# A change to a kernel

A Trainium2 kernel in raw Bass. Each change is traced through the code before it is run; then its result is given, and at the end why.

## The inputs

From the reference program:

~~~python
D_MODEL = 2048
BATCH = 1
SEQ = 256
DEPTH = 2
GRID_W = 64
N_MEM = 256
EPS = 1e-6
RW_HEADS = 16
RW_HEAD = 64
RW_WIDTH = RW_HEADS * RW_HEAD
W_LORA = 64
A_LORA = 64
V_LORA = 32
G_LORA = 160
RW_GN_EPS = 64e-5
AT_HEADS = 16
AT_KV_HEADS = 4
AT_HEAD = 64
AT_Q = AT_HEADS * AT_HEAD
AT_KV = AT_KV_HEADS * AT_HEAD
Q_BLOCK = 128
ROPE_THETA = 10000.0
X_HEADS = 4
X_HEAD = 128
X_WIDTH = X_HEADS * X_HEAD
D_FF = -(-8 * D_MODEL // (3 * 256)) * 256
RW_COLS = 3 * RW_WIDTH + 2 * W_LORA + 2 * A_LORA + G_LORA
AT_COLS = AT_Q + 2 * AT_KV
GATE_COLS = 2 * D_MODEL
IN_COLS = RW_COLS + AT_COLS + GATE_COLS
kernel_name = "bidir_rwkv7_axial_gqa_hybrid"
~~~

The reference program's inputs, by name, type and shape:

~~~text
x: float32 [1, 256, 2048]
mem: float32 [1, 256, 2048]
n_mix_pre: float32 [2, 2048]
n_mix_post: float32 [2, 2048]
n_x_pre: float32 [2, 2048]
n_x_post: float32 [2, 2048]
n_ffn_pre: float32 [2, 2048]
n_ffn_post: float32 [2, 2048]
n_mem: float32 [2, 2048]
w_in: float32 [2, 2048, 9120]
rw_mu_prev: float32 [2, 3488]
rw_mu_next: float32 [2, 3488]
rw_w0: float32 [2, 2, 1024]
rw_w_up: float32 [2, 2, 64, 1024]
rw_a0: float32 [2, 2, 1024]
rw_a_up: float32 [2, 2, 64, 1024]
rw_g_up: float32 [2, 160, 1024]
rw_v0: float32 [1, 1024]
rw_v_down: float32 [1, 1024, 32]
rw_v_up: float32 [1, 32, 1024]
rw_k_k: float32 [2, 1024]
rw_k_a: float32 [2, 1024]
rw_r_k: float32 [2, 16, 64]
rw_ln_w: float32 [2, 1024]
rw_ln_b: float32 [2, 1024]
w_rw_out: float32 [2, 1024, 2048]
at_q_norm: float32 [2, 64]
at_k_norm: float32 [2, 64]
w_at_out: float32 [2, 1024, 2048]
w_o: float32 [2, 2048, 2048]
x_wq: float32 [2, 2048, 512]
x_wkv: float32 [2, 2048, 1024]
x_wo: float32 [2, 512, 2048]
ffn_wg: float32 [2, 2048, 5632]
ffn_wu: float32 [2, 2048, 5632]
ffn_wd: float32 [2, 5632, 2048]
~~~

## The kernel

This version passes the check below. Parts that the changes do not touch are left out, as marked.

~~~python
from contextlib import ExitStack, contextmanager
import numpy as np
# ... lines 3 to 8 stand in the diff
P = 128
D_MODEL, SEQ, DEPTH, N_MEM = 2048, 256, 2, 256
GRID_W = 64
EPS = 1e-6
RW_HEADS, HEAD = 16, 64
RW_WIDTH = RW_HEADS * HEAD
W_LORA = A_LORA = 64
V_LORA, G_LORA = 32, 160
# ... lines 17 to 20 left out
X_HEADS, X_HEAD = 4, 128
X_WIDTH = X_HEADS * X_HEAD
D_FF = -(-8 * D_MODEL // (3 * 256)) * 256
LORA_COLS = 2 * W_LORA + 2 * A_LORA + G_LORA
RW_COLS = 3 * RW_WIDTH + LORA_COLS
AT_COLS = AT_Q + 2 * AT_KV
DECAY = float(np.exp(-0.5))
# ... lines 28 to 35 stand in the diff
CHUNK = 64
NCH = SEQ // CHUNK
FF_PARTS = (16, 16, 12)
LORA_W = (P, P, P, LORA_COLS - 3 * P)
# ... lines 40 to 88 left out
    tok = np.arange(SEQ)
# ... lines 90 to 95 left out
class Tally:
    def __init__(self, sem, scale=1):
        self.sem, self.count, self.loop, self.scale = sem, 0, None, scale
    def at(self, back=0):
        n = (self.count - back) * self.scale
        return n if self.loop is None else self.loop[0] * (self.loop[1] * self.scale) + n
    def next(self, n=1):
        self.count += n
        return self.at()
class Banks:
    def __init__(self, tally, drained):
        self.tally, self.drained = tally, drained
# ... lines 108 to 115 left out
def repeat(eng, times, per):
    start = {t: t.count for t in per}
    with eng.Fori(0, times) as i:
        for t, n in per.items():
            t.loop = (i, n)
        yield i
        for t, n in per.items():
            assert t.count - start[t] == n, (t.sem, t.count - start[t], n)
    for t, n in per.items():
        t.loop = None
        t.count = start[t] + times * n
def encoder_kernel(nc, a, out):
    with ExitStack() as ctx:
        def sb(name, shape):
# ... lines 130 to 146 stand in the diff
        cols = sb("cols", [P, DEPTH, N_COLS])
        cols_mix = sb("cols_mix", [P, DEPTH, 28])
        cols_ka = sb("cols_ka", [P, DEPTH, PAIRS])
        vdown = sb("vdown", [P, PAIRS, V_LORA])
        stat = sb("stat", [P, 64])
# ... lines 152 to 158 stand in the diff
            v = arena[:, off:off + n]
            if len(shape) == 1:
                return v
            return v.rearrange(f"p ({' '.join(names)}) -> p {' '.join(names)}", **dict(zip(names, shape)))
# ... lines 163 to 174 left out
        x_y = view(11776, X_HEADS, SEQ)
# ... lines 176 to 185 left out
        OFF = {32: view(13312, 2, NCH, P),
# ... lines 187 to 218 left out
        Uc = sb("Uc", [P, 2, HEAD])
        St = sb("St", [P, 2, HEAD])
# ... lines 221 to 227 stand in the diff
        work = psum[:, 4:8, :]
        gate_acc = psum[:, 6:8, :]
# ... lines 230 to 244 left out
        s_mem_free = sem("tok_buf_free_for_mem")
        s_gain = sem("gain_row_landed")
        s_gain_free = sem("gain_row_free")
        s_lw = sem("lora_weights_landed")
# ... lines 249 to 254 stand in the diff
        s_gate = sem("gate_unit_emptied")
        s_x_idle = sem("x_idle_from_vector")
        s_x_saved = sem("x_saved_in_dram")
        s_x_back = sem("x_back_in_place")
        s_rows_free = sem("unit_rows_transposed")
# ... lines 260 to 268 left out
        s_for_pe = sem("vector_result_for_tensor")
        s_for_act = sem("vector_result_for_scalar")
        s_from_act = sem("scalar_result_for_vector")
        s_out = sem("output_stored")
        w_in = a["w_in"]
# ... lines 274 to 280 stand in the diff
        def _(sp):
            slab = Tally(s_used)
            sp.dma_start(const[:, :], a["shape_constants"]).then_inc(s_const, 16)
            sp.dma_start(x, a["x"].rearrange("b (t p) d -> p (b t) d", p=P)).then_inc(s_x, 16)
            def load(src, note=False):
                slot = slab.count % RING
                if slab.count >= RING:
                    sp.wait_ge(s_used, slab.at(RING - 1))
                    if note:
                        sp.sem_inc(s_asked, 1)
                slab.next()
                for dst, part in src(ring[:, slot]):
# ... lines 293 to 353 stand in the diff
            sp.dma_start(out.rearrange("b (t p) d -> p (b t) d", p=P), x).then_inc(s_x, 16)
            sp.wait_ge(s_x, 32)
        @block.gpsimd
        def _(pool):
# ... lines 358 to 435 left out
                    pool.dma_start(gain_row, a[name][l].partition_broadcast(P)).then_inc(s_gain, 16)
# ... lines 437 to 442 stand in the diff
            gate = Tally(s_gate)
            gate.next()
            full = Tally(s_full)
            for_pe = Tally(s_for_pe)
            lw = Tally(s_lw, 16)
            scan = Banks(Tally(s_sfull), s_sdrained)
# ... lines 449 to 487 stand in the diff
            def fill(products, aligned=False):
                b = full.count % 4
                if full.count >= 4:
                    pe.wait_ge(s_drained, full.at(3))
                last = products(work[:, b, :])
                n = 1 + (-(full.count + 1) % 4 if aligned else 0)
                last.then_inc(s_full, n)
                full.next(n)
                return full.at()
            def have(n):
                pe.wait_ge(s_drained, n)
            def transpose_unit(ub, tiles, lag, aligned=False):
                pe.wait_ge(s_emptied, emptied.at(lag))
                for b0 in range(0, len(tiles), 2):
                    def go(bank):
                        for j, w in enumerate(tiles[b0:b0 + 2]):
                            for tok in range(TOK):
                                c0 = (b0 + j) * P
                                last = nc.tensor.transpose(bank[0:w, j * SEQ + tok * P:j * SEQ + (tok + 1) * P],
                                                           rows[:, ub, tok, c0:c0 + w], ident)
                        return last
                    fill(go, aligned and b0 + 2 >= len(tiles))
            def transpose_tok(n_src=TOK):
                for tok in range(TOK):
                    pe.wait_ge(s_for_pe, for_pe.next())
                    for g in range(KD // 4):
                        def go(bank):
                            for j in range(4):
# ... lines 516 to 524 stand in the diff
                pe.wait_ge(s_sdrained[b], free)
# ... lines 526 to 548 left out
            for l in range(DEPTH):
                for g in range(2):
                    n = GROUP_ROWS[g]
# ... lines 552 to 569 stand in the diff
                    fill(lambda bank: nc.tensor.matmul(bank, head_ones, sq_tmp, start=True, stop=True))
                    pe.wait_ge(s_for_pe, for_pe.next())
# ... lines 572 to 593 left out
                if l:
                    pe.wait_ge(s_for_pe, for_pe.next())
                    def low(bank):
                        for j in range(PAIRS):
                            last = nc.tensor.matmul(bank[0:V_LORA, 0:SEQ], vdown[:, j, :], v_all[:, j, :],
                                                    start=j == 0, stop=j == PAIRS - 1)
                        return last
# ... lines 601 to 607 stand in the diff
                        for _ in range(n):
                            next(beside, None)
                    pe.wait_ge(s_lw, lw.next(7 if l else 6))
# ... lines 611 to 737 left out
                    def y_turn(bank):
                        for c2 in range(NCH // 2):
                            two_chunks = Yc[:, 2 * c2:2 * c2 + 2, :].rearrange("p c n -> p (c n)")
                            last = nc.tensor.transpose(bank[:, c2 * P:(c2 + 1) * P], two_chunks, ident)
# ... lines 742 to 761 stand in the diff
                    def go(bank):
# ... lines 763 to 768 left out
                for b2 in range(2):
                    def go(bank):
                        for j in range(2):
                            for st in range(2):
                                b = 2 * b2 + j
# ... lines 774 to 802 stand in the diff
                    rows_free.next()
                act.wait_ge(s_used, slab.next(nslab))
                nc.scalar.activation(rows[:, ub, :, 0:width], acc[:, ub, :, 0:width], ACT.Copy).then_inc(s_emptied, 1)
# ... lines 806 to 845 left out
            scan = Banks(Tally(s_sfull), s_sdrained)
            act_bank = [0]
            act.sem_inc(s_gate, 1)
            for l in range(DEPTH):
                act.wait_ge(s_mem, 16 * (l + 1))
# ... lines 851 to 868 stand in the diff
                    exps(HEAD ** -0.5)
                act.wait_ge(s_for_act, for_act.next())
# ... lines 871 to 874 left out
                nc.scalar.activation(lora_in[0:32, 2, 1, :], low_in[0:32, 3, :], ACT.Sigmoid).then_inc(s_from_act, 1)
# ... lines 876 to 882 stand in the diff
                        nc.scalar.activation(tmp2[:, :], tmp2[:, :], ACT.Sigmoid)
                    nc.scalar.activation(sig, sig, ACT.Sigmoid).then_inc(s_from_act, 1)
# ... lines 885 to 923 left out
                    for n in range(NCH):
                        bank = sbank()
                        sdrain(nc.scalar.activation(Wc[:, :, :].rearrange("p d n -> p (d n)"), bank[:, 0:P], ACT.Copy))
                        skip(3 if n < NCH - 1 else 2)
                    root(stat[:, 8:12])
# ... lines 929 to 969 stand in the diff
            for_pe = Tally(s_for_pe)
            for_act = Tally(s_for_act)
            from_act = Tally(s_from_act)
            gain = Tally(s_gain, 16)
            scan = Banks(Tally(s_sfull), s_sdrained)
# ... lines 975 to 980 left out
            def own(ins):
                ins.then_inc(s_dve, 1)
                dve.wait_ge(s_dve, step.next())
# ... lines 984 to 989 left out
            def act_result():
                dve.wait_ge(s_from_act, from_act.next())
            def bank():
                b = full.count % 4
                dve.wait_ge(s_full, full.next())
                return work[:, b, :]
            def drain(ins, n=1, wait=False, aligned=False):
                if aligned:
                    pad = -full.count % 4
                    full.next(pad)
                    n += pad
                ins.then_inc(s_drained, n)
                drained.next(n)
                if wait:
                    dve.wait_ge(s_drained, drained.at())
# ... lines 1005 to 1014 left out
            def skipped():
                b, free = scan.now()
                scan.tally.next()
# ... lines 1018 to 1023 stand in the diff
                act_result()
                act_result()
# ... lines 1026 to 1032 left out
            def turned_rows(gains=None):
                for tok in range(TOK):
                    for g in range(KD // 4):
# ... lines 1036 to 1044 stand in the diff
                    dve.wait_ge(s_x_back, 16 * (l + 1))
# ... lines 1046 to 1049 left out
            def nudge_act():
                dve.sem_inc(s_for_act, 1)
                for_act.next()
# ... lines 1053 to 1076 left out
            for l in range(DEPTH):
                dve.sem_inc(s_mem_free, 1)
                dve.wait_ge(s_mem, 16 * (l + 1))
# ... lines 1080 to 1087 stand in the diff
                        V.tensor_copy(memk[:, 2 * b:2 * b + 1, :], src[:, 0:1, :]).then_inc(s_rows_free, 1)
                        drain(V.tensor_copy(memk[:, 2 * b + 1:2 * b + 2, :], src[:, 1:2, :]))
# ... lines 1090 to 1097 left out
                def shifted(src, t, w, mix, prev, nxt):
                    dst = t
# ... lines 1100 to 1107 stand in the diff
                                k = u * 4 + b * 2 + j
                                zt = streams[:, 0:5:2, k * SEQ:(k + 1) * SEQ]
# ... lines 1110 to 1112 left out
                                ins = shifted(src[:, j * SEQ:(j + 1) * SEQ], zt[:, i, :], P, mx[:, bass.ts(i, 1)], pv[:, bass.ts(i, 1)], nx[:, bass.ts(i, 1)])
                                if j:
# ... lines 1115 to 1120 stand in the diff
                        k = 24 + 2 * b + j
                        w = LORA_W[2 * b + j]
                        ins = shifted(src[0:w, j * SEQ:(j + 1) * SEQ], low_in[0:w, k - 24, :], w, cols_mix[0:w, l, k:k + 1],
                                      col(l, "rw_mu_prev", k)[0:w], col(l, "rw_mu_next", k)[0:w])
                        if j:
                            drain(ins, wait=True)
# ... lines 1127 to 1132 stand in the diff
                        if b or u == 2:
                            V.tensor_copy(dst[:, 0:1, :], src[:, 0:SEQ].rearrange("p (j n) -> p j n", j=1)).then_inc(s_rows_free, 1)
                            drain(V.tensor_copy(dst[:, 1:2, :], src[:, SEQ:2 * SEQ].rearrange("p (j n) -> p j n", j=1)), wait=True, aligned=u == 2)
# ... lines 1136 to 1141 stand in the diff
                    to_pe(V.tensor_tensor(flat(sq_tmp), qi, qi, ALU.mult))
                    src = bank()
                    ins = V.tensor_scalar(flat(rt_tmp), src, 1.0 / HEAD, EPS, ALU.mult, ALU.add)
# ... lines 1145 to 1181 left out
                with repeat(dve, PAIRS, {scan.tally: PER_PAIR, for_pe: 4, for_act: 5, from_act: 3, step: N_STEP[l]}) as i:
# ... lines 1183 to 1331 left out
                    while scan.tally.count - start < PER_PAIR:
                        b, read = scan.now()
# ... lines 1334 to 1350 stand in the diff
                dve.sem_inc(s_x_idle, 1)
                for tok in range(TOK):
# ... lines 1353 to 1362 stand in the diff
                        V.tensor_copy(x_q[:, 2:3, :], src[:, 0:1, :]).then_inc(s_rows_free, 1)
                        drain(V.tensor_copy(x_q[:, 3:4, :], src[:, 1:2, :]), aligned=True)
                    else:
                        drain(V.tensor_copy(x_q[:, 0:2, :], src))
# ... lines 1367 to 1373 stand in the diff
                turned_rows(colv(l, "n_ffn_pre", KD))
# ... lines 1375 to 1406 stand in the diff
    return l * UNITS + n
# ... lines 1408 to 1427 left out
~~~

## The check

Each version is built for the chip and then run in the instruction-level simulator with its race detector on. The run must end, and the outputs must be finite and agree with the reference within bounds. A version can fail by a data race, a semaphore race, a deadlock, NaN or inf, wrong values, a read of memory that it has not written, or a refusal by the build. The simulator fills memory that was never written with NaN and refuses most reads of bytes that still belong to an earlier tile.

## Change 1, to the kernel above

~~~diff
--- before.py
+++ after.py
@@ -3,6 +3,7 @@
 import concourse.bass as bass
 from concourse import mybir
 F32 = mybir.dt.float32
+F32R = mybir.dt.float32r
 ALU = mybir.AluOpType
 ACT = mybir.ActivationFunctionType
 AX_X = mybir.AxisListType.X
@@ -28,8 +29,8 @@
 TOK = SEQ // P
 KD = D_MODEL // P
 UNIT = 512
-SLAB_K = 2
-RING = 4
+RING = 8
+AHEAD = 6
 PAIRS = RW_HEADS // 2
 SCAN_BANKS = 6
 PER_PAIR = 54
@@ -130,17 +131,23 @@
             return ctx.enter_context(nc.sbuf_tensor("sb_" + name, shape, F32))
         def sem(name):
             return ctx.enter_context(nc.semaphore(name))
+        with ExitStack() as places:
+            ring_parts, opT_parts, arena_parts, streams_parts, y_at_parts = (
+                places.enter_context(nc.sbuf_tensor(f"sb_{name}_parts", shape, F32R))
+                for name, shape in (("ring", [P, RING, UNIT]), ("opT", [P, KD, SEQ]), ("arena", [P, 14336]),
+                                    ("streams", [P, 5, D_MODEL]), ("y_at", [P, PAIRS, SEQ])))
+        ring = sb("ring", [P, RING, UNIT])
+        opT = sb("opT", [P, KD, SEQ])
+        arena = sb("arena", [P, 14336])
         streams = sb("streams", [P, 5, D_MODEL])
+        y_at = sb("y_at", [P, PAIRS, SEQ])
         x = streams[:, 1:5:2, :]
         tok_buf = sb("tok_buf", [P, TOK, D_MODEL])
-        opT = sb("opT", [P, KD, SEQ])
-        ring = sb("ring", [P, RING, SLAB_K, UNIT])
         rows = sb("rows", [P, 2, TOK, UNIT])
         r_all, k_all, v_all = (streams[:, b, :].rearrange("p (i n) -> p i n", i=PAIRS) for b in (0, 2, 4))
         y_rw = r_all
         low_in = sb("low_in", [P, 4, SEQ])
         v_first = sb("v_first", [P, PAIRS, SEQ])
-        y_at = sb("y_at", [P, PAIRS, SEQ])
         memk = sb("memk", [P, X_HEADS, N_MEM])
         memv = sb("memv", [P, TOK, X_WIDTH])
         const = sb("const", [P, N_CONST])
@@ -152,7 +159,6 @@
         lora_w = sb("lora_w", [P, 4, P])
         lora_in = sb("lora_in", [P, 3, 2, SEQ])
         v_low = lora_in[32:32 + V_LORA, 2, 1, :]
-        arena = sb("arena", [P, 14336])
         def view(off, *shape):
             n = int(np.prod(shape))
             names = "abcd"[:len(shape)]
@@ -221,7 +227,25 @@
         prow = view(0, DEPTH, 2, P)
         junk = view(0, D_MODEL)
         gain_row = view(2048, D_MODEL)
-        hidT = view(4096, 16, SEQ)
+        tiles8 = lambda t: t.rearrange("p (k n) -> p k n", n=SEQ)
+        ring_high = arena_parts[:, 4096:8192].rearrange("p (s n) -> p s n", s=RING)
+        ring_high_f32 = ring_high.bitcast(F32)
+        op_high = tiles8(arena_parts[:, 8192:12288])
+        op_high_f32 = op_high.bitcast(F32)
+        xy_low = tiles8(arena_parts[:, 11776:12800])
+        hid_high = [tiles8(streams_parts[:, 0, :]), tiles8(streams_parts[:, 2, :])]
+        hid_high_f32 = [t.bitcast(F32) for t in hid_high]
+        hid_low = [tiles8(streams_parts[:, 4, :]), y_at_parts[:, :, :]]
+        def operand(k):
+            return op_high[:, k, :], opT_parts[:, k, :]
+        def y_rw_operand(k):
+            return op_high[:, k, :], tiles8(streams_parts[:, 0, :])[:, k, :]
+        def y_at_operand(k):
+            return op_high[:, PAIRS + k, :], y_at_parts[:, k, :]
+        def x_y_operand(k):
+            return op_high[:, k, :], xy_low[:, k, :]
+        def hidden(k):
+            return hid_high[k // 8][:, k % 8, :], hid_low[k // 8][:, k % 8, :]
         psum = ctx.enter_context(nc.psum_tensor("psum", [P, 8, 512], F32))
         gates = streams[:, 1:5, :].rearrange("p (t b) d -> p t (b d)", t=TOK).rearrange("p t (u n) -> p u t n", n=UNIT)
         acc = psum[:, 0:4, :].rearrange("p (u t) n -> p u t n", t=TOK)
@@ -249,6 +273,9 @@
         s_lw_free = sem("lora_weights_free")
         s_land = [sem(f"slab_landed{i}") for i in range(RING)]
         s_used = sem("slab_used")
+        s_high = sem("slab_high_part_ready")
+        s_split = sem("slab_split")
+        s_operand = sem("operand_split")
         s_asked = sem("branch_weights_asked_for")
         s_emptied = sem("unit_emptied")
         s_branch = sem("branch_unit_emptied")
@@ -274,7 +301,7 @@
         C_LORA, C_Q = 3 * RW_WIDTH, RW_COLS
         C_KV, C_G = RW_COLS + AT_Q, RW_COLS + AT_COLS
         def slabs_of(w2d, ncols):
-            return w2d.rearrange("(s t p) (u n) -> u s p t n", t=SLAB_K, p=P, n=ncols)
+            return w2d.rearrange("(s p) (u n) -> u s p n", p=P, n=ncols)
         rows_landed = Tally(s_rows, 16)
         block = ctx.enter_context(nc.Block())
         @block.sync
@@ -293,61 +320,61 @@
                     sp.dma_start(dst, part).then_inc(s_land[slot], 32 // len(src(ring[:, slot])))
             def whole(part):
                 w = part.shape[-1]
-                return lambda r: [(r[:, :, 0:w], part)]
+                return lambda r: [(r[:, 0:w], part)]
             for l in range(DEPTH):
                 mem_w = slabs_of(a["x_wkv"][l], UNIT)
                 for u in range(2):
-                    for s in range(8):
+                    for s in range(16):
                         load(whole(mem_w[u, s]))
                 rkv = slabs_of(w_in[l][:, 0:3 * RW_WIDTH], UNIT)
-                with repeat(sp, 3, {slab: 16}) as i:
+                with repeat(sp, 3, {slab: 32}) as i:
                     for j in range(2):
-                        v = rkv.rearrange("(i j) s p t n -> j i s p t n", j=2)[j]
-                        for s in range(8):
+                        v = rkv.rearrange("(i j) s p n -> j i s p n", j=2)[j]
+                        for s in range(16):
                             load(whole(v[i, s]))
-                lora = slabs_of(w_in[l][:, C_LORA:C_LORA + LORA_COLS], LORA_COLS)
-                for s in range(8):
+                lora = slabs_of(w_in[l][:, C_LORA:C_LORA + UNIT], UNIT)
+                for s in range(16):
                     load(whole(lora[0, s]))
                 qkv = slabs_of(w_in[l][:, C_Q:C_Q + AT_COLS], UNIT)
                 for u in range(3):
-                    for s in range(8):
+                    for s in range(16):
                         load(whole(qkv[u, s]))
                 gate_w = slabs_of(w_in[l][:, C_G:C_G + 2 * D_MODEL], UNIT)
                 wr, wa = slabs_of(a["w_rw_out"][l], UNIT), slabs_of(a["w_at_out"][l], UNIT)
-                with repeat(sp, PAIRS, {slab: 8}) as i:
+                with repeat(sp, PAIRS, {slab: 16}) as i:
+                    for s in range(16):
+                        load(whole(gate_w[i, s]))
+                with repeat(sp, 4, {slab: 16}) as i:
                     for s in range(8):
-                        load(whole(gate_w[i, s]))
-                with repeat(sp, 4, {slab: 8}) as i:
-                    for s in range(4):
                         load(whole(wr[i, s]), note=s == 0)
-                    for s in range(4):
+                    for s in range(8):
                         load(whole(wa[i, s]))
                 wo = slabs_of(a["w_o"][l], UNIT)
-                with repeat(sp, 4, {slab: 8}) as i:
-                    for s in range(8):
+                with repeat(sp, 4, {slab: 16}) as i:
+                    for s in range(16):
                         load(whole(wo[i, s]))
                 xq = slabs_of(a["x_wq"][l], UNIT)
-                for s in range(8):
+                for s in range(16):
                     load(whole(xq[0, s]))
                 xo = slabs_of(a["x_wo"][l], UNIT)
                 for u in range(4):
-                    for s in range(2):
+                    for s in range(4):
                         load(whole(xo[u, s]))
                 wg, wu = slabs_of(a["ffn_wg"][l], 256), slabs_of(a["ffn_wu"][l], 256)
                 t0 = 0
                 for tiles in FF_PARTS:
                     n = tiles // 2
-                    g_v = wg[t0 // 2:t0 // 2 + n].rearrange("(i j) s p t n -> j i s p t n", j=2)
-                    u_v = wu[t0 // 2:t0 // 2 + n].rearrange("(i j) s p t n -> j i s p t n", j=2)
-                    with repeat(sp, n // 2, {slab: 16}) as i:
+                    g_v = wg[t0 // 2:t0 // 2 + n].rearrange("(i j) s p n -> j i s p n", j=2)
+                    u_v = wu[t0 // 2:t0 // 2 + n].rearrange("(i j) s p n -> j i s p n", j=2)
+                    with repeat(sp, n // 2, {slab: 32}) as i:
                         for j in range(2):
-                            for s in range(8):
-                                load(lambda r, j=j, s=s: [(r[:, :, 0:256], g_v[j][i, s]), (r[:, :, 256:512], u_v[j][i, s])])
+                            for s in range(16):
+                                load(lambda r, j=j, s=s: [(r[:, 0:256], g_v[j][i, s]), (r[:, 256:512], u_v[j][i, s])])
                     wd = slabs_of(a["ffn_wd"][l][t0 * P:(t0 + tiles) * P, :], UNIT)
-                    wd_v = wd.rearrange("(i j) s p t n -> j i s p t n", j=2)
-                    with repeat(sp, 2, {slab: tiles}) as i:
+                    wd_v = wd.rearrange("(i j) s p n -> j i s p n", j=2)
+                    with repeat(sp, 2, {slab: 2 * tiles}) as i:
                         for j in range(2):
-                            for s in range(tiles // 2):
+                            for s in range(tiles):
                                 load(whole(wd_v[j][i, s]))
                     t0 += tiles
             sp.wait_ge(s_out, 1)
@@ -437,6 +464,8 @@
         @block.tensor
         def _(pe):
             slab = Tally(s_used)
+            split = Tally(s_split)
+            ready = Tally(s_operand)
             emptied = Tally(s_emptied)
             branch = Tally(s_branch)
             branch.next(2)
@@ -449,39 +478,38 @@
             scan_before, scan_last, scan_start = None, [None], [0]
             from_act = Tally(s_act_pe)
             from_pool = Tally(s_pool)
-            def unit(ub, nslab, operand, k0=0, width=UNIT, wait=True, between=None):
+            def unit(ub, nslab, operand, width=UNIT, wait=True, between=None):
                 if wait:
                     if emptied.count >= 2:
                         pe.wait_ge(s_emptied, emptied.at(1))
                     emptied.next()
-                for s in range(nslab):
-                    slot, use = slab.count % RING, slab.count // RING + 1
-                    val = 32 * use if slab.loop is None else slab.loop[0] * (slab.loop[1] // RING * 32) + 32 * use
+                for k in range(nslab):
+                    slot = slab.count % RING
                     slab.next()
-                    pe.wait_ge(s_land[slot], val)
-                    for t in range(SLAB_K):
-                        for tok in range(TOK):
-                            k = SLAB_K * s + t
-                            last = nc.tensor.matmul(acc[:, ub, tok, 0:width], operand[:, k0 + k, tok * P:(tok + 1) * P],
-                                                    ring[:, slot, t, 0:width], start=k == 0, stop=k == SLAB_K * nslab - 1)
+                    pe.wait_ge(s_split, split.next())
+                    high, low = operand(k)
+                    w_high, w_low = ring_high[:, slot, 0:width], ring_parts[:, slot, 0:width]
+                    for tok in range(TOK):
+                        c = slice(tok * P, (tok + 1) * P)
+                        nc.tensor.matmul(acc[:, ub, tok, 0:width], high[:, c], w_high, start=k == 0, stop=False)
+                        nc.tensor.matmul(acc[:, ub, tok, 0:width], high[:, c], w_low, start=False, stop=False)
+                        last = nc.tensor.matmul(acc[:, ub, tok, 0:width], low[:, c], w_high, start=False, stop=k == nslab - 1)
                     last.then_inc(s_used, 1)
-                    if between and s == nslab // 2 - 1:
+                    if between and k == nslab // 2 - 1:
                         between()
             def gate_unit():
                 pe.wait_ge(s_gate, gate.at())
                 gate.next()
-                for s in range(8):
+                for k in range(KD):
                     slot, use = slab.count % RING, slab.count // RING + 1
                     pe.wait_ge(s_land[slot], slab.loop[0] * (slab.loop[1] // RING * 32) + 32 * use)
                     slab.next()
-                    for t in range(SLAB_K):
-                        for tok in range(TOK):
-                            k = SLAB_K * s + t
-                            last = nc.tensor.matmul(gate_acc[:, tok, :], opT[:, k, tok * P:(tok + 1) * P], ring[:, slot, t, :],
-                                                    start=k == 0, stop=k == KD - 1)
-                            if (t, tok) == (SLAB_K - 1, TOK - 1):
-                                last.then_inc(s_used, 1)
-                            yield
+                    for tok in range(TOK):
+                        last = nc.tensor.matmul(gate_acc[:, tok, :], opT[:, k, tok * P:(tok + 1) * P], ring[:, slot, :],
+                                                start=k == 0, stop=k == KD - 1)
+                        if tok == TOK - 1:
+                            last.then_inc(s_used, 1)
+                        yield
             def settle():
                 if emptied.count:
                     pe.wait_ge(s_emptied, emptied.at())
@@ -516,9 +544,9 @@
                                 k = 4 * g + j
                                 last = nc.tensor.transpose(bank[:, j * P:(j + 1) * P], tok_buf[:, tok, k * P:(k + 1) * P], ident)
                             return last
-                        n = fill(go)
-                have(n)
+                        fill(go)
                 settle()
+                pe.wait_ge(s_operand, ready.next())
             def sfill(products, pad=0):
                 nonlocal scan_before
                 b, free = scan.now()
@@ -552,18 +580,18 @@
                     fill(lambda bank: nc.tensor.transpose(bank[:, 0:n], prow[0:n, l, g, :], ident[0:n, 0:n]))
             for l in range(DEPTH):
                 transpose_tok()
-                unit(0, 8, opT)
-                unit(1, 8, opT)
+                unit(0, 16, operand)
+                unit(1, 16, operand)
                 transpose_unit(0, [P] * 4, 1)
                 transpose_tok()
-                with repeat(pe, 3, {slab: 16, emptied: 2, full: 4}):
-                    unit(0, 8, opT)
-                    unit(1, 8, opT, between=lambda: transpose_unit(0, [P] * 4, 1))
+                with repeat(pe, 3, {slab: 32, split: 32, emptied: 2, full: 4}):
+                    unit(0, 16, operand)
+                    unit(1, 16, operand, between=lambda: transpose_unit(0, [P] * 4, 1))
                     transpose_unit(1, [P] * 4, 0)
-                unit(0, 8, opT, width=LORA_COLS)
-                unit(1, 8, opT, between=lambda: transpose_unit(0, LORA_W, 1))
-                unit(0, 8, opT, between=lambda: transpose_unit(1, [P] * 4, 1))
-                unit(1, 8, opT, between=lambda: transpose_unit(0, [P] * 4, 1))
+                unit(0, 16, operand, width=LORA_COLS)
+                unit(1, 16, operand, between=lambda: transpose_unit(0, LORA_W, 1))
+                unit(0, 16, operand, between=lambda: transpose_unit(1, [P] * 4, 1))
+                unit(1, 16, operand, between=lambda: transpose_unit(0, [P] * 4, 1))
                 transpose_unit(1, [P] * 2, 0, aligned=True)
                 with repeat(pe, 5, {full: 4, for_pe: 2}):
                     pe.wait_ge(s_for_pe, for_pe.next())
@@ -601,7 +629,7 @@
                     fill(low, aligned=True)
                 pe.wait_ge(s_for_pe, for_pe.next())
                 settle()
-                with repeat(pe, PAIRS, {scan.tally: PER_PAIR, for_pe: 4, from_act: 1, from_pool: 1, slab: 8, gate: 1, lw: 7 if l else 6}):
+                with repeat(pe, PAIRS, {scan.tally: PER_PAIR, for_pe: 4, from_act: 1, from_pool: 1, slab: 16, gate: 1, lw: 7 if l else 6}):
                     scan_start[0] = scan.tally.count
                     beside = gate_unit()
                     def step(n=1):
@@ -742,20 +770,20 @@
                         return last
                     sfill(y_turn, pad=PER_PAIR)
                 pe.wait_ge(s_gate, gate.at())
-                pe.wait_ge(s_for_pe, for_pe.next())
-                with repeat(pe, 4, {slab: 8, branch: 2}):
+                pe.wait_ge(s_operand, ready.next())
+                with repeat(pe, 4, {slab: 16, split: 16, branch: 2}):
                     pe.wait_ge(s_branch, branch.at(1))
-                    unit(0, 4, y_rw, wait=False)
+                    unit(0, 8, y_rw_operand, wait=False)
                     pe.wait_ge(s_branch, branch.at())
-                    unit(1, 4, y_at, wait=False)
+                    unit(1, 8, y_at_operand, wait=False)
                     branch.next(2)
                 pe.wait_ge(s_branch, branch.at())
                 transpose_tok()
-                with repeat(pe, 2, {slab: 16, emptied: 2}):
-                    unit(0, 8, opT)
-                    unit(1, 8, opT)
+                with repeat(pe, 2, {slab: 32, split: 32, emptied: 2}):
+                    unit(0, 16, operand)
+                    unit(1, 16, operand)
                 transpose_tok()
-                unit(0, 8, opT)
+                unit(0, 16, operand)
                 transpose_unit(0, [P] * 4, 0, aligned=True)
                 have(full.at())
                 for b in range(X_HEADS):
@@ -774,29 +802,45 @@
                                 last = nc.tensor.matmul(bank[:, j * SEQ:(j + 1) * SEQ], memv[:, st, b * X_HEAD:(b + 1) * X_HEAD],
                                                         probT[:, b, st * SEQ:(st + 1) * SEQ], start=st == 0, stop=st == 1)
                         return last
-                    n = fill(go, aligned=b2 == 1)
-                have(n)
-                unit(1, 2, x_y)
+                    fill(go, aligned=b2 == 1)
+                pe.wait_ge(s_operand, ready.next())
+                unit(1, 4, x_y_operand)
                 for u in range(1, 4):
-                    unit((u + 1) % 2, 2, x_y)
+                    unit((u + 1) % 2, 4, x_y_operand)
                 transpose_tok()
                 ub = 1
                 for tiles in FF_PARTS:
                     settle()
-                    with repeat(pe, tiles // 4, {slab: 16, emptied: 2, full: 4}):
-                        unit(1, 8, opT)
-                        unit(0, 8, opT, between=lambda: transpose_unit(1, [P] * 2, 1))
-                        transpose_unit(0, [P] * 2, 0, aligned=True)
+                    for half in range(0, tiles, 8):
+                        with repeat(pe, min(8, tiles - half) // 4, {slab: 32, split: 32, emptied: 2, full: 4}):
+                            unit(1, 16, operand)
+                            unit(0, 16, operand, between=lambda: transpose_unit(1, [P] * 2, 1))
+                            transpose_unit(0, [P] * 2, 0, aligned=True)
                     have(full.at())
-                    with repeat(pe, 2, {slab: tiles, emptied: 2}):
-                        unit(1, tiles // 2, hidT)
-                        unit(0, tiles // 2, hidT)
+                    with repeat(pe, 2, {slab: 2 * tiles, split: 2 * tiles, emptied: 2}):
+                        unit(1, tiles, hidden)
+                        unit(0, tiles, hidden)
         @block.scalar
         def _(act):
             slab = Tally(s_used)
+            to_split = Tally(None)
             for_act = Tally(s_for_act)
             rows_free = Tally(s_rows_free)
-            def unit_rows(ub, nslab, width=UNIT, turned=True):
+            def high(n):
+                for _ in range(n):
+                    slot, use = to_split.count % RING, to_split.count // RING + 1
+                    loop = to_split.loop
+                    act.wait_ge(s_land[slot], 32 * use if loop is None else loop[0] * (loop[1] // RING * 32) + 32 * use)
+                    nc.scalar.activation(ring_high[:, slot, :], ring[:, slot, :], ACT.Copy).then_inc(s_high, 1)
+                    to_split.next()
+            def operand_high():
+                for tok in range(TOK):
+                    c = slice(tok * P, (tok + 1) * P)
+                    act.wait_ge(s_for_act, for_act.next())
+                    nc.scalar.activation(op_high[:, :, c], opT[:, :, c], ACT.Copy).then_inc(s_from_act, 1)
+                    from_act.next()
+            def unit_rows(ub, nslab, width=UNIT, turned=True, split=None):
+                high(nslab if split is None else split)
                 if rows_free.count >= 2:
                     act.wait_ge(s_rows_free, rows_free.at(1))
                 if turned:
@@ -851,18 +895,22 @@
                 if l == 0:
                     act.wait_ge(s_x, 16)
                 act.wait_ge(s_for_act, for_act.next())
+                if l == 0:
+                    high(AHEAD)
                 rms(tok_buf)
-                unit_rows(0, 8)
-                unit_rows(1, 8, turned=False)
+                operand_high()
+                unit_rows(0, 16)
+                unit_rows(1, 16, turned=False)
                 act.wait_ge(s_for_act, for_act.next())
                 rms(x)
-                with repeat(act, 3, {slab: 16, rows_free: 2}):
-                    unit_rows(0, 8)
-                    unit_rows(1, 8)
-                unit_rows(0, 8, LORA_COLS)
-                unit_rows(1, 8)
-                unit_rows(0, 8)
-                unit_rows(1, 8)
+                operand_high()
+                with repeat(act, 3, {slab: 32, to_split: 32, rows_free: 2}):
+                    unit_rows(0, 16)
+                    unit_rows(1, 16)
+                unit_rows(0, 16, LORA_COLS)
+                unit_rows(1, 16)
+                unit_rows(0, 16)
+                unit_rows(1, 16, split=16 - AHEAD)
                 with repeat(act, 5, {for_act: 1, from_act: 1}):
                     root(rt_tmp)
                 with repeat(act, AT_KV_HEADS, {for_act: 1, from_act: 1}):
@@ -876,7 +924,7 @@
                 from_act.next()
                 if l:
                     act.wait_ge(s_x_saved, 16 * l)
-                with repeat(act, PAIRS, {scan.tally: PER_PAIR, for_act: 5, from_act: 3, slab: 8}) as i:
+                with repeat(act, PAIRS, {scan.tally: PER_PAIR, for_act: 5, from_act: 3, slab: 16}) as i:
                     start = scan.tally.count
                     act.wait_ge(s_for_act, for_act.next())
                     if l:
@@ -929,41 +977,64 @@
                     bank = sbank()
                     turned_pairs(tmp[:, :].rearrange("p (c k n) -> p c k n", k=2, n=CHUNK), bank)
                     skip(PER_PAIR - (scan.tally.count - start))
-                    act.wait_ge(s_used, slab.next(8))
+                    act.wait_ge(s_used, slab.next(16))
                     act.wait_ge(s_for_act, for_act.next())
                     nc.scalar.activation(gates[:, i], gate_acc, ACT.Sigmoid).then_inc(s_gate, 1)
-                slab.next(4 * 8)
+                nc.scalar.activation(op_high[:, 0:PAIRS, :], y_rw, ACT.Copy)
+                nc.scalar.activation(op_high[:, PAIRS:2 * PAIRS, :], y_at[:, :, :], ACT.Copy).then_inc(s_from_act, 1)
+                from_act.next()
+                to_split.next(PAIRS * 16)
+                high(AHEAD)
+                with repeat(act, 4, {slab: 16, to_split: 16}):
+                    high(16)
+                    slab.next(16)
                 def product(n, nslab, ubs):
                     for j in range(n):
+                        high(nslab)
                         act.wait_ge(s_used, slab.next(nslab))
                         nc.scalar.activation(tok_buf[:, :, j * UNIT:(j + 1) * UNIT], acc[:, ubs[j]], ACT.Copy).then_inc(s_emptied, 1)
-                product(4, 8, (0, 1, 0, 1))
+                operand_high()
+                product(4, 16, (0, 1, 0, 1))
                 act.wait_ge(s_emptied, emptied_now(l, "wo"))
                 rms(tok_buf)
                 act.wait_ge(s_for_act, for_act.next())
                 rms(x)
-                unit_rows(0, 8)
+                operand_high()
+                unit_rows(0, 16, split=16 - AHEAD)
                 exps(X_HEAD ** -0.5)
-                product(4, 2, (1, 0, 1, 0))
+                act.wait_ge(s_for_act, for_act.next())
+                nc.scalar.activation(op_high[:, 0:X_HEADS, :], x_y, ACT.Copy).then_inc(s_from_act, 1)
+                from_act.next()
+                high(AHEAD)
+                product(4, 4, (1, 0, 1, 0))
                 act.wait_ge(s_emptied, emptied_now(l, "xo"))
                 rms(tok_buf)
                 act.wait_ge(s_for_act, for_act.next())
                 rms(x)
-                for tiles in FF_PARTS:
-                    with repeat(act, tiles // 4, {slab: 16, rows_free: 2, from_act: 2}):
-                        for ub in (1, 0):
-                            act.wait_ge(s_rows_free, rows_free.at(1))
-                            rows_free.next()
-                            act.wait_ge(s_used, slab.next(8))
-                            nc.scalar.activation(rows[:, ub, :, 0:256], acc[:, ub, :, 0:256], ACT.Silu).then_inc(s_from_act, 1)
-                            from_act.next()
-                    slab.next(2 * tiles)
+                operand_high()
+                for part, tiles in enumerate(FF_PARTS):
+                    for half in range(0, tiles, 8):
+                        with repeat(act, min(8, tiles - half) // 4, {slab: 32, to_split: 32, rows_free: 2, from_act: 2}):
+                            for ub in (1, 0):
+                                high(16)
+                                act.wait_ge(s_rows_free, rows_free.at(1))
+                                rows_free.next()
+                                act.wait_ge(s_used, slab.next(16))
+                                nc.scalar.activation(rows[:, ub, :, 0:256], acc[:, ub, :, 0:256], ACT.Silu).then_inc(s_from_act, 1)
+                                from_act.next()
+                    if l == DEPTH - 1 and part == len(FF_PARTS) - 1:
+                        high(4 * tiles - AHEAD)
+                    else:
+                        with repeat(act, 2, {to_split: 2 * tiles}):
+                            high(2 * tiles)
+                    slab.next(4 * tiles)
                 act.wait_ge(s_for_act, for_act.next())
                 rms(tok_buf)
         @block.vector
         def _(dve):
             V = nc.vector
             slab = Tally(s_used)
+            split = Tally(s_high)
             full = Tally(s_full)
             drained = Tally(s_drained)
             step = Tally(s_dve)
@@ -1018,6 +1089,11 @@
                 return b, free + 2
             def shave(q):
                 dve.wait_ge(s_sdrained[q[0]], q[1])
+            def low(n):
+                for _ in range(n):
+                    slot = split.count % RING
+                    dve.wait_ge(s_high, split.next())
+                    V.tensor_tensor(ring_parts[:, slot, :], ring[:, slot, :], ring_high_f32[:, slot, :], ALU.subtract).then_inc(s_split, 1)
             def bc(ap, n):
                 return ap.unsqueeze(2).to_broadcast([ap.shape[0], ap.shape[1], n])
             def rms_scale():
@@ -1036,9 +1112,16 @@
                         src = bank().rearrange("p (j n) -> p j n", j=4)
                         dst = opT[:, 4 * g:4 * g + 4, tok * P:(tok + 1) * P]
                         if gains is None:
-                            drain(V.tensor_copy(dst, src))
+                            ins = V.tensor_copy(dst, src)
                         else:
-                            drain(V.tensor_tensor(dst, src, bc(gains[:, 4 * g:4 * g + 4], P), ALU.mult))
+                            ins = V.tensor_tensor(dst, src, bc(gains[:, 4 * g:4 * g + 4], P), ALU.mult)
+                        drain(ins, wait=g == KD // 4 - 1)
+                    nudge_act()
+                for tok in range(TOK):
+                    c = slice(tok * P, (tok + 1) * P)
+                    act_result()
+                    ins = V.tensor_tensor(opT_parts[:, :, c], opT[:, :, c], op_high_f32[:, :, c], ALU.subtract)
+                ins.then_inc(s_operand, 1)
             def post_norm(name):
                 rms_scale()
                 if name == "n_mix_post":
@@ -1080,8 +1163,11 @@
                 if l == 0:
                     dve.wait_ge(s_x, 16)
                 nudge_act()
+                if l == 0:
+                    low(AHEAD)
                 norm_rows(tok_buf)
                 turned_rows(colv(l, "n_mem", KD))
+                low(32)
                 for b in range(2):
                     src = bank().rearrange("p (j n) -> p j n", j=2)
                     if b:
@@ -1100,8 +1186,9 @@
                     own(V.tensor_scalar(dst, src, mix, None, ALU.mult))
                     own(V.scalar_tensor_tensor(dst[:, 1:SEQ], src[:, 0:SEQ - 1], prev, dst[:, 1:SEQ], ALU.mult, ALU.add))
                     return V.scalar_tensor_tensor(dst[:, 0:SEQ - 1], src[:, 1:SEQ], nxt, dst[:, 0:SEQ - 1], ALU.mult, ALU.add)
-                with repeat(dve, 3, {full: 4, drained: 4, step: 16}) as i:
+                with repeat(dve, 3, {full: 4, drained: 4, step: 16, split: 32}) as i:
                     for u in range(2):
+                        low((22, 10)[u])
                         for b in range(2):
                             src = bank()
                             for j in range(2):
@@ -1115,6 +1202,7 @@
                                     drain(ins)
                                 elif b:
                                     ins.then_inc(s_rows_free, 1)
+                low(22)
                 for b in range(2):
                     src = bank()
                     for j in range(2):
@@ -1127,6 +1215,7 @@
                         elif b:
                             ins.then_inc(s_rows_free, 1)
                 for u in range(3):
+                    low((16, 16, 4)[u])
                     for b in range(2 if u < 2 else 1):
                         src = bank()
                         dst = qk[:, 2 * u + b]
@@ -1136,6 +1225,8 @@
                         else:
                             drain(V.tensor_copy(dst, src.rearrange("p (j n) -> p j n", j=2)), wait=True)
                 own(V.tensor_copy(v_at, rows[:, 1, :, AT_KV:2 * AT_KV]))
+                dve.wait_ge(s_used, slab_now(l, "z"))
+                own(V.tensor_tensor(opT[:, :, :], opT_parts[:, :, :].bitcast(F32), op_high_f32, ALU.add))
                 with repeat(dve, 5, {full: 4, drained: 4, for_pe: 2, for_act: 1, from_act: 1, step: 3}) as i:
                     qi = qk[:, i].rearrange("p a b -> p (a b)")
                     flat = lambda t: t.rearrange("p a b -> p (a b)")
@@ -1334,17 +1425,21 @@
                         dve.wait_ge(s_sdrained[b], read)
                         dve.sem_inc(s_sdrained[b], 2)
                         scan.tally.next()
-                dve.sem_inc(s_for_pe, 1)
-                for_pe.next()
                 dve.sem_inc(s_gain_free, 1)
+                act_result()
+                V.tensor_tensor(tiles8(streams_parts[:, 0, :]), y_rw, op_high_f32[:, 0:PAIRS, :], ALU.subtract)
+                V.tensor_tensor(y_at_parts[:, :, :], y_at[:, :, :], op_high_f32[:, PAIRS:2 * PAIRS, :], ALU.subtract).then_inc(s_operand, 1)
+                low(AHEAD)
                 slab.count = slab_now(l, "gates")
-                with repeat(dve, 4, {slab: 8, branch: 2, step: 1}) as i:
+                with repeat(dve, 4, {slab: 16, split: 16, branch: 2, step: 1}) as i:
                     tb_i = tok_buf[:, :, :].rearrange("p t (i n) -> p i t n", i=4)[:, i]
                     gate_a, gate_b = gates[:, 0:4][:, i], gates[:, 4:8][:, i]
-                    dve.wait_ge(s_used, slab.next(4))
+                    low(8)
+                    dve.wait_ge(s_used, slab.next(8))
                     V.tensor_tensor(tb_i, acc[:, 0], gate_a, ALU.mult).then_inc(s_branch, 1)
                     branch.next()
-                    dve.wait_ge(s_used, slab.next(4))
+                    low(8)
+                    dve.wait_ge(s_used, slab.next(8))
                     V.tensor_tensor(gate_b, acc[:, 1], gate_b, ALU.mult).then_inc(s_branch, 1)
                     dve.wait_ge(s_branch, branch.next())
                     own(V.tensor_tensor(tb_i, tb_i, gate_b, ALU.add))
@@ -1353,10 +1448,13 @@
                     dve.sem_inc(s_for_pe, 1)
                     for_pe.next()
                 turned_rows()
+                with repeat(dve, 2, {split: 32}):
+                    low(32)
                 post_norm("n_mix_post")
                 nudge_act()
                 norm_rows(x)
                 turned_rows(colv(l, "n_x_pre", KD))
+                low(16 - AHEAD)
                 for b in range(2):
                     src = bank().rearrange("p (j n) -> p j n", j=2)
                     if b:
@@ -1367,7 +1465,11 @@
                 dve.sem_inc(s_gain_free, 1)
                 softmax(X_HEAD ** -0.5)
                 for b2 in range(2):
-                    drain(V.tensor_copy(x_y[:, 2 * b2:2 * b2 + 2, :], bank().rearrange("p (j n) -> p j n", j=2)), aligned=b2 == 1)
+                    drain(V.tensor_copy(x_y[:, 2 * b2:2 * b2 + 2, :], bank().rearrange("p (j n) -> p j n", j=2)), aligned=b2 == 1, wait=b2 == 1)
+                nudge_act()
+                act_result()
+                V.tensor_tensor(xy_low, x_y, op_high_f32[:, 0:X_HEADS, :], ALU.subtract).then_inc(s_operand, 1)
+                low(AHEAD + 16)
                 post_norm("n_x_post")
                 nudge_act()
                 norm_rows(x)
@@ -1375,32 +1477,45 @@
                 dve.sem_inc(s_gain_free, 1)
                 slab.count = slab_now(l, "ffn")
                 for part, tiles in enumerate(FF_PARTS):
-                    with repeat(dve, tiles // 4, {slab: 16, full: 4, drained: 4, from_act: 2, step: 0}) as i:
+                    for half in range(0, tiles, 8):
+                        b = half // 8
+                        quads = lambda t: t.rearrange("p (i j t) n -> p j i t n", j=2, t=2)
+                        with repeat(dve, min(8, tiles - half) // 4, {slab: 32, split: 32, full: 4, drained: 4, from_act: 2, step: 2}) as i:
+                            for j, ub in enumerate((1, 0)):
+                                low((16, 10)[j])
+                                act_result()
+                                slab.next(16)
+                                V.tensor_tensor(rows[:, ub, :, 0:256], acc[:, ub, :, 256:512], rows[:, ub, :, 0:256], ALU.mult).then_inc(s_emptied, 1)
+                                if j == 0:
+                                    low(6)
+                                src = bank().rearrange("p (t n) -> p t n", t=2)
+                                own(V.tensor_copy(quads(hid_high[b])[:, j][:, i], src))
+                                dve.sem_inc(s_rows_free, 1)
+                                drain(V.tensor_tensor(quads(hid_low[b])[:, j][:, i], src, quads(hid_high_f32[b])[:, j][:, i], ALU.subtract), aligned=j == 1)
+                    def down(i, ahead=0):
                         for j, ub in enumerate((1, 0)):
-                            act_result()
-                            slab.next(8)
-                            V.tensor_tensor(rows[:, ub, :, 0:256], acc[:, ub, :, 256:512], rows[:, ub, :, 0:256], ALU.mult).then_inc(s_emptied, 1)
-                            src = bank().rearrange("p (t n) -> p t n", t=2)
-                            dst = hidT.rearrange("p (i j t) n -> p j i t n", j=2, t=2)[:, j]
-                            V.tensor_copy(dst[:, i, 0:1, :], src[:, 0:1, :]).then_inc(s_rows_free, 1)
-                            drain(V.tensor_copy(dst[:, i, 1:2, :], src[:, 1:2, :]), aligned=j == 1)
-                    with repeat(dve, 2, {slab: tiles, step: 0}) as i:
-                        for j, ub in enumerate((1, 0)):
-                            dve.wait_ge(s_used, slab.next(tiles // 2))
+                            low(tiles - (ahead if j else 0))
+                            dve.wait_ge(s_used, slab.next(tiles))
                             c = tok_buf[:, :, :].rearrange("p t (i j n) -> p j i t n", i=2, j=2)[:, j][:, i]
                             if part == 0:
                                 V.tensor_copy(c, acc[:, ub]).then_inc(s_emptied, 1)
                             else:
                                 V.tensor_tensor(c, c, acc[:, ub], ALU.add).then_inc(s_emptied, 1)
+                    if l == DEPTH - 1 and part == len(FF_PARTS) - 1:
+                        down(0)
+                        down(1, AHEAD)
+                    else:
+                        with repeat(dve, 2, {slab: 2 * tiles, split: 2 * tiles, step: 0}) as i:
+                            down(i)
                 dve.wait_ge(s_emptied, emptied_now(l, "end"))
                 nudge_act()
                 post_norm("n_ffn_post")
             dve.sem_inc(s_out, 1)
 N_STEP = {0: 36, 1: 38}
 def slab_now(l, where):
-    before = {"gates": 16 + 48 + 8 + 24 + 64, "ffn": 16 + 48 + 8 + 24 + 96 + 32 + 8 + 8}[where]
+    before = {"z": 192, "gates": 192 + 128, "ffn": 192 + 128 + 64 + 64 + 16 + 16}[where]
     return l * SLABS + before
-SLABS = 16 + 48 + 8 + 24 + 96 + 32 + 8 + 8 + 8 * 22 + 2 * sum(FF_PARTS)
+SLABS = 192 + 128 + 64 + 64 + 16 + 16 + 16 * 22 + 4 * sum(FF_PARTS)
 UNITS = 2 + 10 + 4 + 1 + 4 + 22 + 4 * len(FF_PARTS)
 def emptied_now(l, where):
     n = {"memv": 2, "wo": 16, "xo": 21, "end": UNITS}[where]
~~~

### Trace

1. Hunks in order.
- `F32R` is added. `SLAB_K` goes, `RING` goes from 4 to 8, `AHEAD = 6`.
- Five F32R `*_parts` tensors are allocated and released, then `ring`, `opT`, `arena`, `streams`, `y_at` are allocated in the same order and shapes.
- `hidT` is replaced by `ring_high` (arena 4096:8192), `op_high` (8192:12288), `xy_low` (11776:12800), `hid_high` and `hid_low`.
- New semaphores: `s_high`, `s_split`, `s_operand`.
- Sync: slabs are one k-tile, counts double, the lora load widens to `UNIT`.
- Tensor: `unit` waits on `s_split` and issues three matmuls per token tile. `have(n)` becomes an `s_operand` wait in `transpose_tok` and before `x_y`, and the branch wait also moves to `s_operand`.
- Scalar: `high`, `operand_high`, copies into `op_high`.
- Vector: `low`, operand subtracts, `opT` restored, FFN hidden split.
- New `slab_now` and `SLABS` constants.

2. Space. `ring` stays at 16 KiB (8×512×4 against 4×2×512×4). The `*_parts` tensors are released, so nothing grows. With the same order and shapes, each alias is meant to sit on its F32 twin.

3. Operand legality. ScalarE and VectorE write F32R in SBUF, and all three matmuls in `unit` pair F32R with F32R. `gate_unit` pairs F32 `opT` with F32 `ring`. The DMAs write the F32 `ring`, so the sync queue needs no cast. The lora load covers columns 3072..3584 of `w_in`, inside `IN_COLS`, and fills the 512 columns that `high` reads. Whether an engine may write F32R, the Trainium skill does not say.

4. Slab counts. Per layer, sync issues 32+96+16+48 = 192, then 128 gate slabs, 64, 64, 16, 16, 352 and 176, for 1008, which equals `SLABS`.
- Scalar before the gates: 6+32+96+48+10 = 192.
- Vector before the gates: 6+32+96+22+36 = 192.
- Split slabs per layer number 880. Both 128 and 880 are multiples of 8, so `split.count % RING` matches the sync slot.
- Last part: `high(4*12-6)` = 42, and `down` gives 12+12+12+6 = 42.
The totals agree.

5. Can `high` overwrite a slot of `ring_high` still being read? Slab n lands only after `sp.wait_ge(s_used, slab.at(RING - 1))`, which is `s_used >= n-7`, so slab n-8 has been consumed. The chain for one slab is land, `s_high`, `s_split`, `s_used`, which orders the slot's reuse.

6. Does the lead of six slabs deadlock?
- Scalar in a unit ending at PE slab m splits up to index m+5, which needs `s_used >= m-2`.
- Layer 0, first unit: scalar splits to index 21, which needs 14 used. Vector's `low(32)` supplies these as they land.
- rkv loop, trip 0, counted from slab 32: `low(22)` reaches 28 split, and PE stops at k=7 of unit 1 (24 used) for `between`. Slab 27 needs 20 used.
- Scalar's first `unit_rows` splits only to 22, waits for 16 used, copies the rows, and then its second `high(16)` supplies 22..27. PE's transpose needs only that copy.
- FFN: `low(16)` reaches 22, the multiply follows, `low(6)` reaches 28, then `bank()`. For j=1, `low(10)` reaches 38 and needs 30 used.
No cycle appears.

7. Can PE overwrite `acc` early in the FFN? `unit` keeps its `s_emptied` wait, and the multiply still follows `act_result()`. This is closed by `.then_inc(s_emptied, 1)`.

8. Removed `have(n)` in `transpose_tok`. Vector drains with `wait=g == KD // 4 - 1`, nudges scalar, takes two `act_result()`, subtracts, and puts `s_operand` on the second subtract. PE's wait therefore follows all drains and both halves. The `s_operand` counts are six `transpose_tok`, one branch and one `x_y` on each side, as far as printed.

9. Can `op_high` be rewritten while PE still reads it? For the second `transpose_tok`, scalar has passed `act.wait_ge(s_used, ...)` for both memory units. At the `x_y` copy it has passed the xq unit's wait. After the branch loop scalar has no `s_used` wait of its own, but `operand_high` waits on `s_for_act`, sent after vector's `dve.wait_ge(s_used, slab.next(8))`. All three cases are ordered.

10. `op_high` against `xy_low`. `op_high` tiles 14 and 15 cover 11776..12288 and overlap `x_y`. The `x_y` copy writes only tiles 0..3 (8192..9216). The next `operand_high` follows `product(4, 4, ...)` and its `s_used` waits, so the overlap is separated in time.

11. `opT` restore. `dve.wait_ge(s_used, slab_now(l, "z"))` waits for 192, so PE has finished its reads, and `own` orders what follows. Whether `qk` or `v_at` are arena views inside 4096..12288 depends on lines left out.

12. After the scan, scalar runs `nc.scalar.activation(op_high[:, 0:PAIRS, :], y_rw, ACT.Copy)`. Who orders it behind vector's last write of `y_rw`?
- The old handoff `dve.sem_inc(s_for_pe, 1)` is removed, and no `nudge_act()` replaces it before `act_result()`.
- Scalar's last wait on vector is the `s_for_act` wait before the gate Sigmoid in trip 7.
- `for_act: 5` is unchanged. This wait protects `gates[:, i]`, which overlays `streams[:, 1:5]`, including `k_all` and `v_all`.
- The increment that meets this wait is in lines left out. If it comes at the end of vector's trip, the copy is ordered, and otherwise it races.
- The scan's arena views in that range must likewise be ordered before `high(AHEAD)`, which writes 4096..7168.
The printed lines leave this open.

13. Same-engine neighbours on VectorE.
- FFN: `own(V.tensor_copy(quads(hid_high[b])...))` waits before the subtract reads it, and `step: 2` matches two `own` calls per trip.
- `dve.sem_inc(s_rows_free, 1)` follows that wait. The bank was filled after the transposes read `rows`, so the release is sound.
- PE reads `hidden` after `have(full.at())`.
- The next part's hidden writes follow vector's `s_used` waits in `down`.
- In the branch step, the first subtract has no increment, and the second carries `s_operand`. The Trainium skill page "PSUM — Partial Sum Buffer" calls the VectorE queue strict FIFO, and PE reads only after the later instruction completes.
- `low` between `s_emptied` producers touches only ring slots.

14. `hid_high` uses `streams` rows 0 and 2, and `hid_low` uses row 4 and `y_at`. `x` is in rows 1 and 3, so there is no overlap. The last reader of rows 0, 2 and 4 was the branch phase, ordered through `s_branch` and `s_used`.

15. The `from_act` tally on scalar gains matched increments: two per `operand_high`, one for the `y_rw` and `y_at` copies together, one for the `x_y` copy. Vector makes the same number of `act_result()` calls. In the down phase scalar runs ahead into the next part's `high(16)`, but the Silu waits for `s_used`, after PE's `settle()`.

16. Precision. Three products drop only low×low, which is small against the high×high term, so values should stay close to the fp32 result.

17. Weighing. Counts, ring reuse and operand handoffs close on printed lines. No fault is certain. The riskiest new access is scalar's copy of `y_rw` into `op_high`, whose only guard is `act.wait_ge(s_for_act, for_act.next())` before the last gate Sigmoid. A data race there or on the arena overlaps ranks first among possible faults, and a build refusal of F32R writes ranks second. The forecast is a pass, with modest confidence.

Verdict before the run: it passes the check (chance of passing: 52 in 100).

### Result

The version passed the check.

## Why change 1 passed

A near version read memory that it had not written, or went out of bounds:

~~~text
RuntimeError: Attempt to read data for sbuf tensor sb_ring (id: 11) accessed memory that's potentially conflicting with
  - sb_ring_parts (line 136, 
~~~

From that version to this one:

~~~diff
--- before.py
+++ after.py
@@ -333,5 +333,5 @@
                         for s in range(16):
                             load(whole(v[i, s]))
-                lora = slabs_of(w_in[l][:, C_LORA:C_LORA + LORA_COLS], LORA_COLS)
+                lora = slabs_of(w_in[l][:, C_LORA:C_LORA + UNIT], UNIT)
                 for s in range(16):
                     load(whole(lora[0, s]))
~~~

The easiest place to break is the lora slab. `high` copies the whole slot, `nc.scalar.activation(ring_high[:, slot, :], ring[:, slot, :], ACT.Copy)`, and `low` reads `ring[:, slot, :]` and writes all 512 columns under another name, `ring_parts[:, slot, :]`. `LORA_COLS` is 64·2 + 64·2 + 160 = 416. In the near version, `whole` loaded only `r[:, 0:w]` with w = 416, so columns 416..511 of the slot were last written as `ring_parts`, by `low` on the slab eight earlier. The full-width read through `ring` then met those bytes. That fits the message: a read of `sb_ring` conflicting with `sb_ring_parts`. The message names no instruction; the reader is likely `high` on the first lora slab, index 128, slot 0.

The rule is the simulator's, stated in the check and borne out by the message: most reads are refused where their bytes still belong to another tensor. The passing version holds the same `high` and `low` lines. They are protected by `slabs_of(w_in[l][:, C_LORA:C_LORA + UNIT], UNIT)`, which rewrites all 512 columns through `ring` from `w_in` columns 3072..3583. The matmul still uses `width=LORA_COLS`, so the extra 96 columns never enter a result. The chip was not run.

The trace in hindsight. Step 3 decided it: the lora load "fills the 512 columns that `high` reads". It did not say that the uncovered 96 columns would belong to `ring_parts`. Step 17 named the `y_rw` copy as the riskiest access rather than this load.

Step 4's counts are right; its "Last part: `high(4*12-6)` = 42" holds for the last layer's last part, as the code's condition says. Step 8 is false in "six `transpose_tok`": the tensor code prints five calls per layer, and scalar prints five `operand_high` calls; vector prints four `turned_rows` calls, so the fifth must stand in left-out lines. Its conclusion that the `s_operand` counts match is not harmed. Step 6's `m+5` and `m-2` hold only if m is the number of slabs used by the end of the unit; with m as the last slab's index, counted from 0 as in step 5, they are `m+6` and `m-1`.

Steps 8, 11 and 12 rested on left-out lines, step 2 assumed that the aliases share addresses, and step 3 left F32R writes open. The result settles these for the check: the build accepts F32R writes, and no race was reported on `op_high` or the arena overlaps.

To carry over. When a change aliases one SBUF region under two tensor names and reads a slot at full width, check that every load into that slot, the narrow ones included, rewrites every column that is read under the reading name.
